# A change to a kernel

A Trainium2 kernel in Tile. Each change is traced through the code before it is run; then its result is given, and at the end why.

## The inputs

From the reference program:

~~~python
D_MODEL = 1024
BATCH = 1
SEQ = 512
DEPTH = 1
MIX_WIDTH = D_MODEL
GMLP_WIDTH = MIX_WIDTH // 2
RWKV_WIDTH = MIX_WIDTH - GMLP_WIDTH
HEAD_DIM = 64
GMLP_HEADS = GMLP_WIDTH // HEAD_DIM
RWKV_HEADS = RWKV_WIDTH // HEAD_DIM
CHUNK = 128
DECAY_LORA = 32
ICLR_LORA = 32
GATE_LORA = 96
RWKV_PROJ = 3 * RWKV_WIDTH + DECAY_LORA + ICLR_LORA + GATE_LORA
IN_WIDTH = 2 * GMLP_WIDTH + RWKV_PROJ
N_GROUPS = 4
EXPERTS_PER_GROUP = 8
N_EXPERTS = N_GROUPS * EXPERTS_PER_GROUP
TOP_K = 2
EXPERT_HIDDEN = 512
MOE_BLOCK = 128
RMS_EPS = 1e-6
LN_EPS = 1e-5
GN_EPS = 64e-5
DEPTH_2 = 2
PLE_DIM = 256
N_EVEN = (DEPTH_2 + 1) // 2
N_ODD = DEPTH_2 // 2
SSD_HEADS = 16
SSD_HEAD_DIM = 64
SSD_INNER = SSD_HEADS * SSD_HEAD_DIM
SSD_GROUPS = 2
SSD_HPG = SSD_HEADS // SSD_GROUPS
SSD_STATE = 128
SSD_CONV = 4
SSD_CHUNK = 128
SSD_XBC = SSD_INNER + 2 * SSD_GROUPS * SSD_STATE
SC_DIM = 1024
SC_CONV = 3
MIX_IN = SSD_INNER + SSD_XBC + SSD_HEADS + 3 * SC_DIM
MIX_OUT = SSD_INNER + SC_DIM
def setup_inputs(seed=0):
    out = dict(first_inputs(seed))
    for name, value in second_inputs(seed + 1).items():
        if name != "x":
            out[name + "_2"] = value
    return out
def setup_inputs(seed=0):
    import zlib
    import numpy as np
    out = dict(_drawn_inputs(seed))
    spreads = {}
    factors = {'ada_b': 4.974,
     'norm1_g': 3.462,
     'gmlp_ln_w': 7.621,
     'gmlp_ln_b': 29.05,
     'gmlp_bs': 3.46,
     'rwkv_w2': 6.962,
     'rwkv_a0': 2.727,
     'rwkv_k_k': 26.138,
     'rwkv_k_a': 5.449,
     'rwkv_gn_w': 27.071,
     'rwkv_gn_b': 46.335,
     'norm2_g': 3.524,
     'router_group_b': 8.0,
     'router_expert_b': 22.628,
     'ssd_conv_b_2': 8.0,
     'ssd_d_2': 4.399,
     'ssd_norm_w_2': 29.595,
     'b_qkv_2': 8.0,
     'attn_sinks_2': 8.0,
     'b_o_2': 5.052,
     'b_ple_gate_2': 8.0}
    for name, (base, spread) in spreads.items():
        noise = np.random.default_rng([zlib.crc32(name.encode()), seed]).standard_normal(out[name].shape)
        drawn = base * np.exp(spread * noise) if base else spread * noise
        out[name] = jnp.asarray(drawn.astype(out[name].dtype))
    for name, factor in factors.items():
        out[name] = (out[name] * factor).astype(out[name].dtype)
    return out
~~~

## The kernel

This version passes the check below. Parts that the changes do not touch are left out, as marked.

~~~python
import math
from contextlib import ExitStack
from itertools import zip_longest
import numpy as np
import concourse.bass as bass
import concourse.tile as tile
from concourse import mybir
F32 = mybir.dt.float32
F32R = mybir.dt.float32r
BF16 = mybir.dt.bfloat16
I32 = mybir.dt.int32
U32 = mybir.dt.uint32
AF = mybir.ActivationFunctionType
OP = mybir.AluOpType
AX = mybir.AxisListType
PSUM = bass.MemoryType.PSUM
T = 512
WT = 1024
D = 1024
DC = D // 128
E05 = math.exp(-0.5)
ALPHA = 4.0 ** 0.25
PV = {}
_pv_n = 0
def _pv(name, cols):
    global _pv_n
    PV[name] = (_pv_n, cols)
    _pv_n += cols
# ... lines 29 to 36 left out
NPV = _pv_n
_zr = 1024
WIN_GROUPS = [np.arange(_zr + 1536, _zr + 1664), np.arange(_zr + 1568, _zr + 1696)]
# ... lines 40 to 43 left out
WIN_HEAD = [((0, 1), range(4)), ((2, 3), range(4)), ((4,), range(8)), ((0, 1), range(4, 8)), ((2, 3), range(4, 8))]
WOUT_A = 6
def k_split(n, kk=8):
    return [min(WT // n, kk - k) for k in range(0, kk, WT // n)]
def pack_cols(w, groups):
    out = []
    for g in groups:
        k = 0
        for kt in k_split(len(g), w.shape[0] // 128):
            out.append(w[k * 128:(k + kt) * 128][:, g].reshape(kt, 128, len(g)).transpose(1, 0, 2).reshape(128, -1))
            k += kt
    return np.concatenate(out, axis=1)
CONST = {}
# ... lines 57 to 59 left out
    ph, q64 = p % 64, np.arange(64)[None, :]
# ... lines 61 to 92 left out
CONSTS = {n: _const_array(n) for n in ("c0", "c1", "c2", "c3")}
QPERM = np.concatenate([np.arange(64 * h, 64 * h + 64) for c_ in range(2) for i_ in range(4)
# ... lines 95 to 98 left out
    def pv(v):
        return np.asarray(v).reshape(-1, 128).T
# ... lines 101 to 148 left out
class Core:
    def __init__(self, tc, ctx, A):
        self.tc, self.nc, self.A, self.ctx = tc, tc.nc, A, ctx
        nc = self.nc
        pool = lambda **k: ctx.enter_context(tc.tile_pool(**k))
        self.cp = pool(name="cp", bufs=1)
        self.psx = None
        self.pvt = self.cp.tile([128, NPV], F32, name="pvt")
        nc.sync.dma_start(self.pvt, A["pv"])
        self.cst = {}
        self.const("c0", self.cp)
    def const(self, n, pool):
        self.cst[n] = pool.tile([128, CONSTS[n].shape[1]], F32, name="cst_" + n)
        self.nc.sync.dma_start(self.cst[n], self.A[n])
    def c(self, n):
        w, o, m = CONST[n]
        return self.cst[w][:, o:o + m]
    def pv(self, n, i=None):
        o, m = PV[n]
        return self.pvt[:, o:o + m] if i is None else self.pvt[:, o + i:o + i + 1]
    def open_x(self):
        self.xs = ExitStack()
        self.xp = self.xs.enter_context(self.tc.tile_pool(name="xp", bufs=1, side="right", reuse_waits="tile"))
        self.x = self.xp.tile([128, DC, T], F32, name="x")
    def close_x(self):
        self.xs.close()
    def banks(self, **n):
        if self.psx:
            self.psx.close()
        self.psx = ExitStack()
        self.ctx.push(self.psx)
        self.psp = {k: self.psx.enter_context(self.tc.tile_pool(name="ps_" + k, bufs=v, space=PSUM))
                    for k, v in n.items()}
    def weights(self, es, raw, hi, lo):
        self.raw, self.hip, self.lop = ([es.enter_context(self.tc.tile_pool(name=n, bufs=b, reuse_waits="tile"))]
                                        for n, b in (("raw", raw), ("hip", hi), ("lop", lo)))
    def mm(self):
        return self.psp["mm"].tile([128, T], F32, name="mm")
    def aux(self, tag="aux"):
        return self.psp[tag].tile([128, T], F32, name=tag)
    def wtile(self, pools, dt, name):
        return pools[0].tile([128, WT], dt, name=name)
    def load(self, src, kt, n):
        r = self.wtile(self.raw, F32, "raw")
        self.nc.sync.dma_start(r[:, :kt * n].rearrange("p (k n) -> p k n", k=kt), src)
        return r, kt, n
    def conv(self, r, kt, n):
        nc = self.nc
        m = kt * n
        hi, lo = self.wtile(self.hip, F32R, "whi"), self.wtile(self.lop, F32R, "wlo")
        nc.scalar.activation(hi[:, :m], r[:, :m], AF.Copy)
        nc.vector.tensor_tensor(lo[:, :m], r[:, :m], hi[:, :m], op=OP.subtract)
        return [(hi[:, i * n:(i + 1) * n], lo[:, i * n:(i + 1) * n]) for i in range(kt)]
    def prep(self, src, kt, n):
        return self.conv(*self.load(src, kt, n))
    def prep_cols(self, w, c0, n, k0=0, kn=None):
        kn = kn or w.shape[0] // 128
        per = WT // n
        out = []
        k = k0
        while k < k0 + kn:
            kt = min(per, k0 + kn - k)
            out += self.prep(w[k * 128:(k + kt) * 128, c0:c0 + n].rearrange("(k p) n -> p k n", p=128), kt, n)
            k += kt
        return out
    def mm3(self, ps, w, xh, xl, start, stop):
        nc = self.nc
        h, l = w
        nc.tensor.matmul(ps, h, xh, start=start, stop=False)
        nc.tensor.matmul(ps, h, xl, start=False, stop=False)
        nc.tensor.matmul(ps, l, xh, start=False, stop=stop)
    def split(self, src, xh, xl):
        self.nc.scalar.activation(xh, src, AF.Copy)
        self.nc.vector.tensor_tensor(xl, src, xh, op=OP.subtract)
    def linear(self, ws, x, evac, k_outer=False):
        n = ws[0][0].shape[1]
        nm = n // 128
        K = len(ws)
# ... lines 227 to 240 left out
    def rsqrt(self, v, r0, tmp=None):
        nc = self.nc
        nc.scalar.activation(r0, v, AF.Abs_reciprocal_sqrt)
        if tmp is None:
            nc.vector.tensor_tensor(v, v, r0, op=OP.mult)
            nc.vector.scalar_tensor_tensor(v, v, -0.5, r0, op0=OP.mult, op1=OP.mult)
        else:
            nc.scalar.activation(tmp, r0, AF.Square)
            nc.vector.scalar_tensor_tensor(v, v, -0.5, tmp, op0=OP.mult, op1=OP.mult)
        nc.vector.scalar_tensor_tensor(r0, v, 1.5, r0, op0=OP.add, op1=OP.mult)
        return r0
class Weave:
    HOP = 0.15
    def __init__(self, tc):
        self.tc = tc
        self.now, self.done, self.tasks, self.beats, self.free = 0.0, set(), [], [], dict(v=0.0, a=0.0)
    def add(self, name, gen, after=(), pace=None, lead=0.0):
        self.tasks.append(dict(name=name, gen=gen, after=set(after), ready=None, pace=pace, lead=lead))
    def beat(self, gen, start, period):
        self.beats.append([start, period, gen])
    def then(self, ops):
        at = self.now
        for op in ops.split():
            at = max(at + self.HOP, self.free[op[0]]) + float(op[1:])
            self.free[op[0]] = at
        return at + self.HOP if ops else at
    def run(self, until=None):
# ... lines 268 to 292 left out
    def end(self):
        for b in self.beats:
            for _ in b[2] or ():
                pass
def rms(K, t, xs):
    nc, c = K.nc, K.c
    ss = K.aux()
    for k in range(DC):
        sq = t(k % 2)
        nc.scalar.activation(sq, xs[k], AF.Square)
        nc.tensor.matmul(ss, c("ones"), sq, start=(k == 0), stop=(k == DC - 1))
    v = t(2)
    nc.vector.tensor_scalar(v, ss, 1.0 / D, 1e-6, op0=OP.mult, op1=OP.add)
    return K.rsqrt(v, t(3), t(0))
def first(K, dbg):
# ... lines 308 to 311 left out
    pool = lambda **k: es.enter_context(tc.tile_pool(**k))
    act = pool(name="act", bufs=8)
    er = ExitStack()
    rw = er.enter_context(tc.tile_pool(name="rw", bufs=1))
    rw2 = er.enter_context(tc.tile_pool(name="rw2", bufs=3))
    rt_ = ExitStack()
    rt = rt_.enter_context(tc.tile_pool(name="rt", bufs=2))
    t = lambda n: rt.tile([128, T], F32, name="s_" + n, bufs=2)
# ... lines 320 to 323 left out
    for h in range(2):
        for i in range(4):
            k = 4 * h + i
            xt = act.tile([128, T], F32, name="xl")
            nc.sync.dma_start(xt, A["xT"][128 * k:128 * k + 128, :])
            xin.append(xt)
    mod = K.cp.tile([128, 48], F32, name="mod")
    def ada_half(f):
        acc = rw.tile([128, 512], F32, name="acc")
# ... lines 333 to 354 left out
    def ada_steps(c0, n):
        acc = rw.tile([128, n], F32, name="acc")
# ... lines 357 to 370 left out
    def modulate(f):
        G = K.cp.tile([128, 4], F32, name=f"nG{f}")
        nc.vector.scalar_tensor_tensor(G, mod[:, 8 + 4 * f:12 + 4 * f], 1.0, pv("norm1_g")[:, 4 * f:4 * f + 4],
                                       op0=OP.add, op1=OP.mult)
        for i in range(4):
# ... lines 376 to 378 left out
            xh = act.tile([128, T], F32R, name="xh")
            xl = act.tile([128, T], F32R, name="xl")
# ... lines 381 to 390 left out
    def win_head(i):
        return K.prep(A["w_in"][:, i * WT:(i + 1) * WT].rearrange("p (k n) -> p k n", k=8), 8, 128)
    def win(g):
        n = len(WIN_GROUPS[g])
        ws, o = [], off[g]
        for kt in k_split(n):
            ws += K.prep(A["w_in"][:, o:o + kt * n].rearrange("p (k n) -> p k n", k=kt), kt, n)
            o += kt * n
        return ws
    def wout(m):
        if m < 8:
            o = m * WOUT_A * 128
            return K.prep(A["w_out_a"][:, o:o + WOUT_A * 128].rearrange("p (k n) -> p k n", k=WOUT_A), WOUT_A, 128)
        m -= 8
        return K.prep(A["w_out_b"][m * 128:(m + 1) * 128, None, :], 1, 1024)
# ... lines 406 to 408 left out
    AHEAD = 2
    def take():
        while todo and len(made) < AHEAD + 1:
            made.append(todo.pop(0)())
        return made.pop(0)
    omm = rw.tile([128, 14], F32, name="omm")
    o = PV["mu_l0"][0]
    nc.vector.tensor_scalar(omm, pvt[:, o:o + 14], -1.0, 1.0, op0=OP.mult, op1=OP.add)
    oka = rw.tile([128, 4], F32, name="oka")
    nc.vector.tensor_scalar(oka, pv("k_a"), -1.0, 1.0, op0=OP.mult, op1=OP.add)
    def shift(ps, out, name, i):
        col = PV[name][0] + i
        nc.scalar.activation(out, ps, AF.Copy, scale=omm[:, col - o:col - o + 1])
        nc.vector.scalar_tensor_tensor(out[:, 1:], ps[:, :T - 1], pvt[:, col:col + 1], out[:, 1:],
                                       op0=OP.mult, op1=OP.add)
    wa2 = rw.tile([64, 512], F32, name="wa2")
    nc.gpsimd.dma_start(wa2, A["wa2"])
    g2 = rw.tile([128, 512], F32, name="g2")
    nc.gpsimd.memset(g2[:32], 0.0)
    nc.gpsimd.dma_start(g2[32:], A["g2"])
    lx = rw.tile([128, T], F32, name="lx")
    lg = rw.tile([128, T], F32, name="lg")
    heads = [K.mm(), K.mm(), K.aux("inv"), K.aux("ix"), K.aux("it")]
    def head(ms, f, tiles):
        for i in range(4):
            for m in ms:
                w = tiles[m][i] if m < 4 else tiles[m][4 * f + i]
                K.mm3(heads[m], w, *h[4 * f + i], start=(f + i == 0), stop=(f + i == 4))
                yield
# ... lines 438 to 449 left out
    tiles = [t0[:4], t0[4:], t1[:4], t1[4:], tv]
# ... lines 451 to 456 left out
    Z = {}
    yT = {}
    keep = lambda n: rw2.tile([128, T], F32, name="q_" + n)
    for _ in head((2, 3, 4), 1, tiles):
        pass
    for m in range(3):
        Z[0, m] = rt.tile([128, T], F32, name="z_" + "rkv"[m])
        shift(heads[2 + m], Z[0, m], ("mu_r", "mu_k", "mu_v")[m], 0)
    def lin_pair(j):
        for m in range(3):
            ws = take()
            ps = K.mm()
            for k in range(8):
                K.mm3(ps, ws[k], *h[k], start=(k == 0), stop=(k == 7))
                if k < 7:
                    yield (0.64, "", "a0.95 v1.13") if k == 0 else (0.64, "")
            o = rt.tile([128, T], F32, name="z_" + "rkv"[m])
            shift(ps, o, ("mu_r", "mu_k", "mu_v")[m], j)
            Z[j, m] = o
            yield (0.64, "", "a0.57 v0.66") if m < 2 else (0.64, "a0.57 v0.66")
    c8 = lambda t: t.rearrange("p (c t) -> p c t", t=64)
    HS = (slice(0, 64), slice(64, 128))
    CC = [slice(i * 64, (i + 1) * 64) for i in range(8)]
    mb = lambda n, w=8: c(n)[:, None, :].to_broadcast([128, w, 64])
    ST = {}
    def prod(l, r, same=False, bank="aux"):
        ps = K.aux(bank)
        for cc in CC:
            for s in HS:
                nc.tensor.matmul(ps[s, cc], l[s, cc], r[s] if same else r[s, cc], start=True, stop=True)
        return ps
    def tok(src, o):
        ps = K.aux()
        for cc in CC:
            for s in HS:
                nc.tensor.matmul(ps[s, cc], src[s, cc], c("i64")[s], start=True, stop=True)
        nc.scalar.activation(o, ps, AF.Copy)
        return o
    def rwkv_a(j):
# ... lines 496 to 515 left out
        fc = rw2.tile([128, 8], F32, name="q_fc")
# ... lines 517 to 530 left out
        art = rw2.tile([128, 8, 2, 64], F32, name="q_art")
# ... lines 532 to 539 left out
        nt = rw.tile([128, T], F32, name="s_nt", bufs=2)
# ... lines 541 to 575 left out
        S = keep("S")
        nc.scalar.activation(S, prod(ktt, vt), AF.Copy)
        yield 1.28, "", "a0.5"
        U, y1 = keep("U"), rw2.tile([128, T], F32, name="q_y1", bufs=4)
# ... lines 580 to 584 left out
    def part(t, sz, w):
        return t.rearrange("p (c b u s) -> p c b u s", c=8, u=2, s=sz)[:, :, :, w, :]
    def rwkv_inv(j):
        nt = ST[j]["nt"]
        X, XT = rw.tile([128, T], F32, name="s_X"), keep("XT")
# ... lines 590 to 595 left out
        for sz in (2, 4, 8, 16, 32):
            P = rw.tile([128, T], F32, name="s_P")
# ... lines 598 to 634 left out
    def rwkv_out(j):
# ... lines 636 to 638 left out
        py = K.aux()
# ... lines 640 to 648 left out
        nc.vector.tensor_tensor(y, py, y, op=OP.add)
# ... lines 650 to 653 left out
        sq = rw.tile([128, T], F32, name="o_sq")
# ... lines 655 to 658 left out
        ri = K.rsqrt(sq, rw.tile([128, T], F32, name="o_ri"))
# ... lines 660 to 667 left out
    def gmlp_v(q):
        wv = take()
        for b in range(4):
# ... lines 671 to 680 left out
            if q == 0:
                vn.append(rw.tile([128, 512], F32, name="vn", bufs=4))
# ... lines 683 to 686 left out
            st = rw2.tile([128, 6], F32, name="gst")
            nc.vector.bn_stats(st, v)
            ag = rw2.tile([128, 2], F32, name="gag")
            nc.vector.bn_aggr(ag, st)
            sd = rw2.tile([128, 1], F32, name="gsd")
            nc.vector.tensor_scalar(sd, ag[:, 1:2], 1e-5, None, op0=OP.add)
            rs = K.rsqrt(sd, rw2.tile([128, 1], F32, name="grs"))
# ... lines 694 to 737 left out
    def fin(i, y):
        xh = act.tile([128, T], F32R, name="xh")
        xl = act.tile([128, T], F32R, name="xl")
        K.split(y, xh, xl)
        yT[i] = (xh, xl)
    def add_x(m, ps):
        nc.vector.scalar_tensor_tensor(K.x[:, m, :], ps, mod[:, 16 + m:17 + m], K.x[:, m, :], op0=OP.mult, op1=OP.add)
    def out_a():
        for m in range(8):
            ws = take()
            ps = K.mm()
            for k in range(WOUT_A):
                K.mm3(ps, ws[k], *yT[k], start=(k == 0), stop=(k == WOUT_A - 1))
                yield (0.64, "", "a0.95 v1.13") if k == 0 else (0.64, "")
            add_x(m, ps)
# ... lines 753 to 755 left out
        after = [DENSE[i - 1] for i in [DENSE.index(n)] if i] + dict(L2=["A0"], L3=["A1"], u=["A3"]).get(n, [])
# ... lines 757 to 782 left out
    def square():
        nc.tensor.matmul(K.ss, c("ones"), sqs[0], start=(len(done) == 0), stop=(len(done) == 7))
        done.append(sqs.pop(0))
    done = []
    for m in range(8):
# ... lines 788 to 794 left out
        sqs.append(rw.tile([128, T], F32, name="o_sq" if m % 2 else "o_ri"))
# ... lines 796 to 803 left out
DENSE = ["L1", "v0", "L2", "v1", "L3", "u"]
LEAD = dict(A=0.0, I=0.0, Q=15.5, O=16.8)
PACE = dict(L1=1.6, v0=0.91, L2=1.52, v1=3.16, L3=2.5, u=1.35, out=1.98)
BIG = 1.0e6
SLOTS = 2 * T
BLK = 96
MORE = 10
def moe(K, dbg):
    tc, nc, A = K.tc, K.nc, K.A
    c, pv, mod = K.c, K.pv, K.mod
    ET = mybir.EngineType
    K.mid = K.ctx.enter_context(tc.tile_pool(name="mid", bufs=1))
    es = ExitStack()
    K.weights(es, 6, 7, 7)
    pool = lambda **k: es.enter_context(tc.tile_pool(reuse_waits="tile", **k))
    mo = pool(name="mo", bufs=1)
    mo2 = pool(name="mo2", bufs=2)
    xsort = mo.tile([128, DC, SLOTS + BLK], F32, name="xsort")
# ... lines 822 to 825 left out
    rwt = mo.tile([128, DC, 36], F32, name="rwt")
    nc.gpsimd.dma_start(rwt, A["rw"].rearrange("(k p) n -> p k n", p=128))
    rbt = mo.tile([128, 1], F32, name="rbt")
    nc.gpsimd.dma_start(rbt[:36], A["rb"])
    one16, bef16 = mo.tile([128, 128], BF16, name="one16"), mo.tile([128, 128], BF16, name="bef16")
# ... lines 831 to 833 left out
    def weights(name, e):
        src = A["moe_" + name][e]
        if len(src.shape) == 3:
            src = src.rearrange("o k n -> (o k) n")
        src = src.rearrange("(p k) n -> p k n", p=128)
        kt = WT // src.shape[2]
        hs = []
        for k in range(0, src.shape[1], kt):
            hs += K.prep(src[:, k:k + kt, :], kt, src.shape[2])
        return hs
    raw0 = [K.load(gate0[:, k:k + 2, :], 2, 512) for k in range(0, 8, 2)]
    er = ExitStack()
    rt = er.enter_context(tc.tile_pool(name="rt", bufs=1, reuse_waits="tile"))
    h2 = rt.tile([128, DC, T], F32, name="h2")
    ps_l = K.mm()
    v = rt.tile([128, T], F32, name="n0")
    nc.vector.tensor_scalar(v, K.ss, 1.0 / D, 1e-6, op0=OP.mult, op1=OP.add)
    r = K.rsqrt(v, rt.tile([128, T], F32, name="n1"), rt.tile([128, T], F32, name="n2"))
    G = mo.tile([128, DC], F32, name="nG")
# ... lines 853 to 858 left out
    LT = rt.tile([36, T], F32, name="LT")
# ... lines 860 to 863 left out
    L = rt.tile([128, 4, 36], F32, name="L")
    nc.vector.tensor_copy(L.rearrange("p b n -> p (b n)"), ps_l[:, :144])
    for b in range(4):
        ht = rt.tile([128, D], F32, name="ht", bufs=2)
# ... lines 868 to 874 left out
    def sm(shape, dt=F32, p=None):
        n[0] += 1
        return (p or rt).tile([128] + shape, dt, name=f"r{n[0]}")
    V = nc.vector
    io = lambda name, m: c(name)[:, None, :].to_broadcast([128, 4, m])
    bc = lambda a, m: a[:, :, None].to_broadcast([128, 4, m])
    def first_max(x, m, iob):
        mx, eq, mn, oh = sm([4]), sm([4, m]), sm([4]), sm([4, m])
        V.tensor_reduce(mx, x, axis=AX.X, op=OP.max)
        V.tensor_tensor(eq, x, bc(mx, m), op=OP.is_equal)
        V.tensor_tensor(eq, eq, io(iob, m), op=OP.mult)
        V.tensor_reduce(mn, eq, axis=AX.X, op=OP.min)
        V.tensor_tensor(oh, io(iob, m), bc(mn, m), op=OP.is_equal)
        return mx, oh
# ... lines 889 to 911 left out
    E = [E2[:, 0], E2[:, 1]]
# ... lines 913 to 936 left out
    V.tensor_reduce(pos, tmp, axis=AX.X, op=OP.add)
    posi, pm, pb = sm([2, 4], I32), sm([2, 4], I32), sm([2, 4], I32)
    V.tensor_copy(posi, pos)
    V.tensor_scalar(pm, posi, 127, None, op0=OP.bitwise_and)
    V.tensor_scalar(pb, posi, 7, None, op0=OP.arith_shift_right)
    pmf, pbf = sm([2, 4]), sm([2, 4])
    V.tensor_copy(pmf, pm)
    V.tensor_copy(pbf, pb)
    ps_t = K.aux()
    for i in range(2):
        B = sm([4, 8])
        V.tensor_tensor(B, c("io16")[:, None, :8].to_broadcast([128, 4, 8]), bc(pbf[:, i, :], 8), op=OP.is_equal)
        V.tensor_tensor(B, B, bc(c("tok"), 8), op=OP.mult)
        for b in range(4):
            R = rt.tile([128, 128], F32, name="R", bufs=3)
            V.tensor_scalar(R, c("io128"), pmf[:, i, b:b + 1], None, op0=OP.is_equal)
            nc.tensor.matmul(ps_t[:, :8], R, B[:, b, :], start=(i == 0 and b == 0), stop=(i == 1 and b == 3))
    tki = sm([8], I32)
    V.tensor_copy(tki, ps_t[:, :8])
    rank = sm([2, 4], p=mo)
    V.tensor_tensor(tmp, E2, both(rk3[:, :4, :]), op=OP.mult)
    V.tensor_reduce(rank, tmp, axis=AX.X, op=OP.add)
    yrow = sm([2, 4], p=mo)
    V.tensor_scalar(yrow[:, 0, :], c("tok"), 1.0, None, op0=OP.add)
    V.tensor_scalar(yrow[:, 1, :], c("tok"), float(T + 1), None, op0=OP.add)
    wtk = sm([2, 4], p=mo)
    V.tensor_copy(wtk, wt)
    ps_y = K.aux()
    for i in range(2):
        for b in range(4):
            R = rt.tile([128, 128], F32, name="R", bufs=3)
            V.tensor_scalar(R[:, :BLK], c("io128")[:, :BLK], rank[:, i, b:b + 1], None, op0=OP.is_equal)
            B = rt.tile([128, 64], F32, name="B2", bufs=3)
            V.tensor_scalar(B[:, :32], E[i][:, b, :], yrow[:, i, b:b + 1], None, op0=OP.mult)
            V.tensor_scalar(B[:, 32:], E[i][:, b, :], wt[:, i, b:b + 1], None, op0=OP.mult)
            nc.tensor.matmul(ps_y[:BLK, :64], R[:, :BLK], B, start=(i == 0 and b == 0), stop=(i == 1 and b == 3))
    def rows_of(ps, m, mk):
        f, yi, w = mk("f", [m]), mk("yi", [m], I32), mk("w", [m])
        f, yi, w, ps = f[:BLK], yi[:BLK], w[:BLK], ps[:BLK]
        V.tensor_scalar(f, ps[:, :m], 0.5, BIG, op0=OP.is_lt, op1=OP.mult)
        V.tensor_tensor(f, f, ps[:, :m], op=OP.add)
        V.tensor_scalar(yi, f, -1.0, None, op0=OP.add)
        V.tensor_copy(w, ps[:, m:2 * m])
        return yi, w
    yi, ws = rows_of(ps_y, 32, lambda _, sh, dt=F32: sm(sh, dt, p=mo))
    for r in raw0:
        wg0 += K.conv(*r)
    V.memset(xsort[:, :, SLOTS:], 0.0)
    x0 = [mo.tile([128, DC, BLK], F32R, name=n_) for n_ in ("x0h", "x0l")]
    for s in range(8):
        xg = h2.rearrange("p k t -> p (k t)")[:, s % 4 * D:s % 4 * D + D]
        nc.gpsimd.indirect_dma_start(out=xg, out_offset=None, in_=h2d,
                                     in_offset=bass.IndirectOffsetOnAxis(ap=tki[:, s:s + 1], axis=0))
        xv = xg.rearrange("p (f k) -> p k f", k=8)
        for q in range(2):
            ps = K.aux()
            for i in range(4):
                nc.tensor.transpose(ps[:, i * 128:(i + 1) * 128], xv[:, 4 * q + i, :], c("ident"))
            o = xsort[:, 4 * q:4 * q + 4, s * 128:(s + 1) * 128]
            ps = ps.rearrange("p (k t) -> p k t", k=4)
            if s == 0:
                K.split(ps[:, :, :BLK], x0[0][:, 4 * q:4 * q + 4, :], x0[1][:, 4 * q:4 * q + 4, :])
            (nc.scalar.copy if q else V.tensor_copy)(o, ps)
    nx, qe, qs = sm([32], p=mo), sm([32], p=mo), sm([32], p=mo)
    V.tensor_scalar(nx, cnt, BLK + 0.5, None, op0=OP.is_gt)
    for lim in range(2 * BLK, T, BLK):
        V.scalar_tensor_tensor(nx, cnt, lim + 0.5, nx, op0=OP.is_gt, op1=OP.add)
    V.tensor_tensor_scan(qe, nx, zero32, 0.0, op0=OP.add, op1=OP.add)
    V.tensor_tensor(qs, qe, nx, op=OP.subtract)
    nxi = sm([1], I32, p=mo)
    V.tensor_copy(nxi, qe[:, 31:32])
    E32 = [sm([4, 32], p=mo) for _ in range(2)]
    for i in range(2):
        nc.gpsimd.tensor_copy(E32[i], E[i])
    E = E32
    er.close()
    wk = pool(name="wk", bufs=2)
    pl = pool(name="pl", bufs=1)
    def lin(ps, xh, xl, ww, n0=0):
        for k in range(len(ww)):
            wh, wl = ww[k]
            wh, wl = wh[:, n0:n0 + 512], wl[:, n0:n0 + 512]
            nc.tensor.matmul(ps, xh[:, k, :], wh, start=(k == 0), stop=False)
            nc.tensor.matmul(ps, xl[:, k, :], wh, start=False, stop=False)
            nc.tensor.matmul(ps, xh[:, k, :], wl, start=False, stop=(k == len(ww) - 1))
    def gated(e, start, wg=None):
        if start is None:
            xh, xl = x0
        else:
            xh = wk.tile([128, DC, BLK], F32R, name="exh")
            xl = wk.tile([128, DC, BLK], F32R, name="exl")
            K.split(xsort[:, :, bass.ds(start, BLK)], xh, xl)
        pg, pu = K.mm()[:BLK], K.mm()[:BLK]
        lin(pg, xh, xl, wg or weights("gate", e))
        g = wk.tile([BLK, 512], F32, name="eg")
        nc.scalar.activation(g, pg, AF.Silu)
        lin(pu, xh, xl, weights("up", e))
        V.tensor_tensor(g, g, pu, op=OP.mult)
        return g
    def turned(g):
        gv = g.rearrange("p (f k) -> p k f", k=4)
        pt = K.aux()
        for k in range(4):
            nc.tensor.transpose(pt[:, k * BLK:(k + 1) * BLK], gv[:, k, :], c("ident")[:BLK, :BLK])
        hh = wk.tile([128, 4, BLK], F32R, name="ehh")
        hl = wk.tile([128, 4, BLK], F32R, name="ehl")
        K.split(pt[:, :4 * BLK].rearrange("p (k t) -> p k t", k=4), hh, hl)
        return hh, hl
    def down(e, hh, hl, yi, w):
        wd = weights("down", e)
        y = wk.tile([BLK, D], F32, name="ey")
        for q in range(2):
            pd = K.aux()[:BLK]
            lin(pd, hh, hl, wd, q * 512)
            nc.scalar.activation(y[:, q * 512:(q + 1) * 512], pd, AF.Copy, scale=w)
        nc.gpsimd.indirect_dma_start(out=yd, out_offset=bass.IndirectOffsetOnAxis(ap=yi, axis=0),
                                     in_=y, in_offset=None, bounds_check=2 * T - 1, oob_is_err=False)
    def overflow(total):
        eo = ExitStack()
        ov = eo.enter_context(tc.tile_pool(name="ov", bufs=1))
        om = lambda n, shape, dt=F32: ov.tile([128] + shape, dt, name="o_" + n)
        ge, lt_, t8 = om("ge", [16, 32]), om("lt", [16, 32]), om("t8", [16, 32])
        q3 = c("io16")[:, :, None].to_broadcast([128, 16, 32])
        b3 = lambda t: t[:, None, :].to_broadcast([128, 16, 32])
        V.tensor_tensor(ge, q3, b3(qe), op=OP.is_ge)
        eqf, stf = om("eqf", [16]), om("stf", [16])
        V.tensor_reduce(eqf, ge, axis=AX.X, op=OP.add)
        V.tensor_scalar(eqf, eqf, 31.0, None, op0=OP.min)
        V.tensor_tensor(lt_, q3, b3(qs), op=OP.is_ge)
        V.tensor_tensor(ge, lt_, ge, op=OP.subtract)
        V.tensor_tensor(t8, q3, b3(qs), op=OP.subtract)
        V.tensor_scalar(t8, t8, 1.0, float(BLK), op0=OP.add, op1=OP.mult)
        V.tensor_tensor(t8, t8, b3(st), op=OP.add)
        V.tensor_tensor(t8, t8, ge, op=OP.mult)
        V.tensor_reduce(stf, t8, axis=AX.X, op=OP.add)
        eqi, sqi = om("eqi", [16], I32), om("sqi", [16], I32)
        V.tensor_copy(eqi, eqf)
        V.tensor_copy(sqi, stf)
        qt, pl_ = om("qt", [2, 4]), om("pl", [2, 4])
        blk, tmp = om("blk", [2, 4]), om("tmp", [4, 32])
        V.tensor_scalar(blk, rank, BLK - 0.5, None, op0=OP.is_gt)
        for lim in range(2 * BLK, T, BLK):
            V.scalar_tensor_tensor(blk, rank, lim - 0.5, blk, op0=OP.is_gt, op1=OP.add)
        V.scalar_tensor_tensor(pl_, blk, -float(BLK), rank, op0=OP.mult, op1=OP.add)
        for i in range(2):
            V.tensor_tensor(tmp, E[i], qs[:, None, :].to_broadcast([128, 4, 32]), op=OP.mult)
            V.tensor_reduce(qt[:, i, :], tmp, axis=AX.X, op=OP.add)
        V.tensor_tensor(qt, qt, blk, op=OP.add)
        V.tensor_scalar(blk, blk, 0.5, None, op0=OP.is_gt)
        V.tensor_tensor(qt, qt, blk, op=OP.mult)
        V.tensor_scalar(qt, qt, -1.0, None, op0=OP.add)
        ps = K.aux()
        for i in range(2):
            for b in range(4):
                R, B = om("R", [BLK]), om("B", [32])
                V.tensor_scalar(R, c("io128")[:, :BLK], pl_[:, i, b:b + 1], None, op0=OP.is_equal)
                V.tensor_scalar(B[:, :16], c("io16"), qt[:, i, b:b + 1], yrow[:, i, b:b + 1], op0=OP.is_equal, op1=OP.mult)
                V.tensor_scalar(B[:, 16:], c("io16"), qt[:, i, b:b + 1], wtk[:, i, b:b + 1], op0=OP.is_equal, op1=OP.mult)
                nc.tensor.matmul(ps[:BLK, :32], R, B, start=(i == 0 and b == 0), stop=(i == 1 and b == 3))
        yq, wq = rows_of(ps, 16, om)
        with tc.For_i(0, total, 1) as q:
            why = "blocks and experts are counted on the chip"
            e = nc.values_load(eqi[0:1, bass.ds(q, 1)], engines=(ET.SP,), min_val=0, max_val=31,
                               skip_runtime_bounds_check_because=why)
            start = nc.values_load(sqi[0:1, bass.ds(q, 1)], engines=(ET.Activation, ET.DVE), min_val=0, max_val=SLOTS,
                                   skip_runtime_bounds_check_because=why)
            y1, w1 = om("y1", [1], I32), om("w1", [1])
            y1, w1 = y1[:BLK], w1[:BLK]
            V.tensor_copy(y1, yq[:, bass.ds(q, 1)])
            V.tensor_copy(w1, wq[:, bass.ds(q, 1)])
            e = bass.ds(e, 1)
            down(e, *turned(gated(e, start)), y1, w1)
        eo.close()
    hid = None
    for e in range(32):
        start = None
        if e:
            start = nc.values_load(sti[0:1, e:e + 1], engines=(ET.Activation, ET.DVE), min_val=0, max_val=SLOTS,
                                   skip_runtime_bounds_check_because="the starts are sums of the experts' counts")
        g = gated(e, start, None if e else wg0)
        if e:
            down(e - 1, *hid, yi[:, e - 1:e], ws[:, e - 1:e])
        hid = turned(g)
    down(31, *hid, yi[:, 31:], ws[:, 31:])
    K.ple = tc.dram_tile([2, D, T], F32, name="ple")
    def ple_parts(i):
        p = pl.tile([128, 2, T], F32, name="p")
        nc.sync.dma_start(p, A["pT"][i].rearrange("(k p) t -> p k t", p=128))
        ph, pl_ = pl.tile([128, 2, T], F32R, name="ph"), pl.tile([128, 2, T], F32R, name="pl")
        K.split(p, ph, pl_)
        return ph, pl_, [K.prep(A["w_ple"][i][k * 128:(k + 1) * 128, None, :], 1, D)[0] for k in range(2)]
    def ple(i, ph, pl_, wp):
        for m in range(8):
            ms = slice(m * 128, m * 128 + 128)
            ps = K.mm()
            for k in range(2):
                K.mm3(ps, (wp[k][0][:, ms], wp[k][1][:, ms]), ph[:, k, :], pl_[:, k, :], start=(k == 0), stop=(k == 1))
            o = pl.tile([128, T], F32, name="po", bufs=2)
            nc.scalar.activation(o, ps, AF.Copy)
            nc.gpsimd.dma_start(K.ple[i, ms, :], o)
    ple(0, *ple_parts(0))
    total = nc.values_load(nxi[0:1, 0:1], min_val=0, max_val=MORE,
                           skip_runtime_bounds_check_because="no more blocks lie beyond the experts' first")
    with tc.If(total > 0):
        overflow(total)
    rooms = xsort.rearrange("p k s -> p (k s)")
    ys = []
    for b in range(4):
        for i in range(2):
            o = (2 * b + i) * D
            ys.append(rooms[:, o:o + D])
            nc.sync.dma_start(ys[-1], yd[i * T + b * 128:i * T + (b + 1) * 128, :])
    parts1 = ple_parts(1)
    ss = K.mm()
    K.r = K.xp.tile([128, T], F32, name="r3")
    for b in range(4):
        y0, y1 = ys[2 * b:2 * b + 2]
        bs = slice(b * 128, (b + 1) * 128)
        V.tensor_tensor(y0, y0, y1, op=OP.add)
        for q in range(2):
            ps = K.aux()
            for i in range(4):
                nc.tensor.transpose(ps[:, i * 128:(i + 1) * 128], y0[:, (4 * q + i) * 128:(4 * q + i + 1) * 128],
                                    c("ident"))
            for i in range(4):
                k = 4 * q + i
                V.scalar_tensor_tensor(K.x[:, k, bs], ps[:, i * 128:(i + 1) * 128], mod[:, 40 + k:41 + k],
                                       K.x[:, k, bs], op0=OP.mult, op1=OP.add)
            sq = wk.tile([128, 4, 128], F32, name="eg")
            nc.scalar.activation(sq, K.x[:, 4 * q:4 * q + 4, bs], AF.Square)
            for i in range(4):
                nc.tensor.matmul(ss[:, bs], c("ones"), sq[:, i, :], start=(q == 0 and i == 0), stop=(q == 1 and i == 3))
        v = wk.tile([128, 128], F32, name="cv")
        V.tensor_scalar(v, ss[:, bs], 1.0 / D, 1e-6, op0=OP.mult, op1=OP.add)
        K.rsqrt(v, K.r[:, bs])
    ple(1, *parts1)
    es.close()
HALVES = (slice(0, T // 2), slice(T // 2, T))
class LayerNorm:
    def __init__(self, K, t):
        self.K, self.t = K, t
        self.s, self.q = t("s"), t("q")
        self.n = [0, 0]
    def add(self, x, half=None):
        nc = self.K.nc
        sl = slice(0, T) if half is None else HALVES[half]
        hs = (0, 1) if half is None else (half,)
        if self.n[hs[0]] == 0:
            nc.scalar.activation(self.s[:, sl], x[:, sl], AF.Copy)
            nc.scalar.activation(self.q[:, sl], x[:, sl], AF.Square)
        else:
            sq = self.t("sq")
            nc.scalar.activation(sq[:, sl], x[:, sl], AF.Square)
            nc.vector.tensor_tensor(self.s[:, sl], self.s[:, sl], x[:, sl], op=OP.add)
            nc.vector.tensor_tensor(self.q[:, sl], self.q[:, sl], sq[:, sl], op=OP.add)
        for h in hs:
            self.n[h] += 1
    def finish(self, half):
        K, nc = self.K, self.K.nc
        sl = HALVES[half]
        p1, p2 = K.aux(), K.aux()
        nc.tensor.matmul(p1[:, sl], K.c("ones"), self.s[:, sl], start=True, stop=True)
        nc.tensor.matmul(p2[:, sl], K.c("ones"), self.q[:, sl], start=True, stop=True)
        m, v = self.s[:, sl], self.q[:, sl]
        nc.scalar.activation(m, p1[:, sl], AF.Copy, scale=1.0 / D)
        sq = self.t("sq")[:, sl]
        nc.scalar.activation(sq, p1[:, sl], AF.Square, scale=1.0 / D)
        nc.vector.scalar_tensor_tensor(v, p2[:, sl], 1.0 / D, sq, op0=OP.mult, op1=OP.subtract)
        nc.vector.tensor_scalar(v, v, 0.0, 1e-5, op0=OP.max, op1=OP.add)
        self.m, self.r = m, K.rsqrt(v, self.t("r")[:, sl], sq)
    def apply(self, x, half, g, b, xh, xl):
        nc = self.K.nc
        sl = HALVES[half]
        x, xh, xl = x[:, sl], xh[:, sl], xl[:, sl]
        nc.vector.tensor_tensor(x, x, self.m, op=OP.subtract)
        nc.vector.tensor_tensor(x, x, self.r, op=OP.mult)
        nc.vector.tensor_scalar(x, x, g, b, op0=OP.mult, op1=OP.add)
        self.K.split(x, xh, xl)
def second(K, out, dbg=None):
    tc, nc, A = K.tc, K.nc, K.A
    c, pv, V = K.c, K.pv, nc.vector
    es = ExitStack()
    K.weights(es, 4, 7, 7)
    rows = K.mid.tile([128, 304], F32, name="rows2")
    r_ = A["rows2"]
    nc.gpsimd.dma_start(rows, bass.AP(tensor=r_.tensor, offset=r_.offset, ap=[[0, 128], [1, 304]]))
    dtb, alog, snk, bv = rows[:, 0:16], rows[:, 16:32], rows[:, 32:48], rows[:, 48:304]
    chunks = lambda: [K.x[:, k, :] for k in range(DC)]
    act = es.enter_context(tc.tile_pool(name="act", bufs=16, reuse_waits="tile"))
    pair = lambda: (act.tile([128, T], F32R, name="xh"), act.tile([128, T], F32R, name="xl"))
    eb = ExitStack()
    fp = eb.enter_context(tc.tile_pool(name="fn", bufs=1, reuse_waits="tile"))
    xs_ = chunks()
    x3 = []
    for k in range(DC):
        V.scalar_tensor_tensor(xs_[k], xs_[k], pv("final_g", k), K.r, op0=OP.mult, op1=OP.mult)
        xh, xl = pair()
        K.split(xs_[k], xh, xl)
        x3.append((xh, xl))
    xd = tc.dram_tile([D, T], F32, name="xd")
    for k in range(DC):
        nc.scalar.dma_start(xd[k * 128:(k + 1) * 128, :], xs_[k])
    eb.close()
    K.close_x()
    eb = ExitStack()
    sp = eb.enter_context(tc.tile_pool(name="ssd", bufs=1, reuse_waits="tile"))
    sp2 = eb.enter_context(tc.tile_pool(name="ssd2", bufs=2, reuse_waits="tile"))
    t1 = lambda n, m=T: sp.tile([128, m], F32, name="s_" + n)
    t2 = lambda n, m=T: sp2.tile([128, m], F32, name="s2_" + n)
    def group(c0, n=256):
        return K.prep_cols(A["w_mix"], c0, n)
    xf, Bf, Cf = [None] * 8, [None] * 2, [None] * 2
    def ev_conv(m):
        def ev(i, ps):
            j = m + i
            o = sp.tile([128, T], F32, name=f"s_xbc{j}")
            tmp = t2("cv")
            nc.scalar.activation(tmp, ps, AF.Identity, scale=pv("conv3", j), bias=pv("conv_b", j))
            for d in (1, 2, 3):
                V.scalar_tensor_tensor(tmp[:, d:], ps[:, :T - d], pv(f"conv{3 - d}", j), tmp[:, d:],
                                       op0=OP.mult, op1=OP.add)
            nc.scalar.activation(o, tmp, AF.Silu)
            if j < 8:
                xf[j] = o
            elif j < 10:
                Bf[j - 8] = o
            else:
                Cf[j - 10] = o
        return ev
    K.linear(group(1024 + 1024), x3, ev_conv(8), k_outer=True)
    K.linear(group(1024 + 1280), x3, ev_conv(10))
    wdr = t1("wdr", 128)
    nc.gpsimd.dma_start(wdr.rearrange("p (k n) -> p k n", n=16), A["w_dt"].rearrange("(k p) n -> p k n", p=128))
    wdh, wdl = sp.tile([128, 128], F32R, name="wdh"), sp.tile([128, 128], F32R, name="wdl")
    K.split(wdr, wdh, wdl)
    ps = K.mm()
    for k in range(DC):
        ks = slice(k * 16, k * 16 + 16)
        K.mm3(ps[:16], (wdh[:, ks], wdl[:, ks]), *x3[k], start=(k == 0), stop=(k == DC - 1))
    dtT = t1("ar")
    nc.scalar.activation(dtT[:16], ps[:16], AF.Copy)
    ps = K.mm()
    for b in range(4):
        nc.tensor.transpose(ps[:, b * 16:(b + 1) * 16], dtT[:16, b * 128:(b + 1) * 128], c("ident")[:16, :16])
    u = sp.tile([128, 4, 16], F32, name="d_u")
    V.tensor_tensor(u, ps[:, :64].rearrange("p (b h) -> p b h", b=4), dtb[:, None, :].to_broadcast([128, 4, 16]), op=OP.add)
    sm = lambda n: sp.tile([128, 4, 16], F32, name="d_" + n)
    fl = lambda t: t.rearrange("p b h -> p (b h)")
    y, z, w = sm("y"), sm("z"), sm("w")
    nc.scalar.activation(y, u, AF.Abs)
    nc.scalar.activation(y, y, AF.Exp, scale=-1.0)
    V.tensor_scalar(z, y, 2.0, None, op0=OP.add)
    V.reciprocal(z, z)
    V.tensor_tensor(z, z, y, op=OP.mult)
    V.tensor_tensor(w, z, z, op=OP.mult)
    V.tensor_scalar(y, w, 1.0 / 17, 1.0 / 15, op0=OP.mult, op1=OP.add)
    for i in range(13, 0, -2):
        V.tensor_tensor(y, y, w, op=OP.mult)
        V.tensor_scalar(y, y, 1.0 / i, None, op0=OP.add)
    V.tensor_tensor(y, y, z, op=OP.mult)
    V.tensor_scalar(u, u, 0.0, None, op0=OP.max)
    dt = sm("dt")
    V.scalar_tensor_tensor(dt, y, 2.0, u, op0=OP.mult, op1=OP.add)
    na = t1("na", 16)
    nc.scalar.activation(na, alog, AF.Exp)
    da = sm("da")
    V.scalar_tensor_tensor(da, dt, -1.0, na[:, None, :].to_broadcast([128, 4, 16]), op0=OP.mult, op1=OP.mult)
    ps = K.aux()
    nc.tensor.matmul(ps[:, :64], c("su"), fl(da), start=True, stop=True)
    acs = sm("acs")
    V.tensor_copy(fl(acs), ps[:, :64])
    ps = K.aux()
    nc.tensor.matmul(ps[:, :64], c("ones"), fl(da), start=True, stop=True)
    dec, dtd = sm("dec"), sm("dtd")
    V.tensor_tensor(fl(dtd), ps[:, :64], fl(acs), op=OP.subtract)
    nc.scalar.activation(fl(dec), ps[:, :64], AF.Exp)
    nc.scalar.activation(dtd, dtd, AF.Exp)
    V.tensor_tensor(dtd, dtd, dt, op=OP.mult)
    ps = K.aux()
    nc.tensor.matmul(ps[:64, :128], fl(da), c("su"), start=True, stop=True)
    ar = t1("ar2", 128)
    V.tensor_copy(ar[:64], ps[:64, :128])
    ard = tc.dram_tile([64, 128], F32, name="ard")
    nc.gpsimd.dma_start(ard, ar[:64])
    for m in range(0, 8, 2):
        K.linear(group(1024 + m * 128), x3, ev_conv(m))
    ysc = []
    def short(i0):
        wb, wc, wh = (group(2560 + o + i0 * 128) for o in (0, 1024, 2048))
        for i in range(2):
            j = i0 + i
            cut = lambda ws: [(a[:, i * 128:(i + 1) * 128], b[:, i * 128:(i + 1) * 128]) for a, b in ws]
            pp = {}
            K.linear(cut(wc), x3, lambda m, ps: pp.update(c=ps))
            a = t1("sc")
            nc.scalar.activation(a, pp["c"], AF.Copy)
            K.linear(cut(wh), x3, lambda m, ps: pp.update(h=ps))
            V.tensor_tensor(a, pp["h"], a, op=OP.mult)
            o = t1("so")
            nc.scalar.activation(o, a, AF.Copy, scale=pv("sc2", j))
            for d in (1, 2):
                V.scalar_tensor_tensor(o[:, d:], a[:, :T - d], pv(f"sc{2 - d}", j), o[:, d:], op0=OP.mult, op1=OP.add)
            K.linear(cut(wb), x3, lambda m, ps: pp.update(b=ps))
            V.tensor_tensor(o, pp["b"], o, op=OP.mult)
            xh, xl = pair()
            K.split(o, xh, xl)
            ysc.append((xh, xl))
    state = {}
    def ssd(b, g):
        bs = slice(b * 128, (b + 1) * 128)
        hs = slice(g * 8, g * 8 + 8)
        px = K.aux()
        for i in range(4):
            nc.tensor.transpose(px[:, i * 128:(i + 1) * 128], xf[4 * g + i][:, bs], c("ident"))
        p3 = px.rearrange("p (h d) -> p h d", d=64)
        h3 = lambda t: t.rearrange("p (h d) -> p h d", d=64)
        xdt = t2("xdt")
        V.tensor_tensor(h3(xdt), p3, dt[:, b, hs, None].to_broadcast([128, 8, 64]), op=OP.mult)
        ps = K.aux()
        nc.tensor.matmul(ps[:, :128], Bf[g][:, bs], Cf[g][:, bs], start=True, stop=True)
        cb = t2("cb", 128)
        V.tensor_tensor(cb, ps[:, :128], c("su"), op=OP.mult)
        row = sp.tile([128, 8, 128], F32, name="s2_row")
        nc.scalar.dma_start(row, bass.AP(tensor=ard.tensor, offset=ard.offset + (b * 16 + g * 8) * 128,
                                         ap=[[0, 128], [128, 8], [1, 128]]))
        M = sp.tile([128, 8, 128], F32, name="s2_M")
        for h in range(8):
            V.tensor_scalar(M[:, h, :], row[:, h, :], acs[:, b, g * 8 + h:g * 8 + h + 1], 0.0,
                            op0=OP.subtract, op1=OP.min)
        nc.scalar.activation(M, M, AF.Exp)
        V.tensor_tensor(M, M, cb[:, None, :].to_broadcast([128, 8, 128]), op=OP.mult)
        if b:
            nc.scalar.activation(row, row, AF.Exp)
            V.tensor_tensor(row, row, Cf[g][:, None, bs].to_broadcast([128, 8, 128]), op=OP.mult)
        py = K.aux()
        for h in range(8):
# ... lines 1373 to 1402 left out
        def ev(i, ps, m0):
            m = m0 + i
            sg = t2("cv")
            nc.scalar.activation(sg, ps, AF.Silu)
            V.tensor_tensor(xf[m], xf[m], sg, op=OP.mult)
            sq = t2("cv")
            nc.scalar.activation(sq, xf[m], AF.Square)
            if "a" not in acc:
                acc["a"] = t1("v")
                V.tensor_copy(acc["a"], sq)
            else:
                V.tensor_tensor(acc["a"], acc["a"], sq, op=OP.add)
# ... lines 1415 to 1430 left out
    lp = es.enter_context(tc.tile_pool(name="lp", bufs=1, reuse_waits="tile"))
    lp2 = es.enter_context(tc.tile_pool(name="lp2", bufs=2, reuse_waits="tile"))
    lt = lambda n: lp.tile([128, T], F32, name="l_" + n)
    lt2 = lambda n: lp2.tile([128, T], F32, name="l2_" + n)
    def cols(ws, m):
        return [(a[:, m * 128:(m + 1) * 128], b[:, m * 128:(m + 1) * 128]) for a, b in ws]
    def residual(ws, ys, m0, ln=None, scale=ALPHA, bias=None, k_outer=False):
        K.linear(ws, ys, lambda i, ps: add_to(m0 + i, ps, None, ln, scale, bias), k_outer)
    def add_to(m, ps, half, ln, scale, bias):
        sl = slice(0, T) if half is None else HALVES[half]
        x, ps = K.x[:, m, sl], ps[:, sl]
        if bias is not None:
            nc.scalar.activation(x, x, AF.Identity, scale=scale, bias=pv(bias, m))
            V.tensor_tensor(x, x, ps, op=OP.add)
        elif scale == 1.0:
            V.tensor_tensor(x, x, ps, op=OP.add)
        else:
            V.scalar_tensor_tensor(x, x, scale, ps, op0=OP.mult, op1=OP.add)
        if ln:
            ln.add(K.x[:, m, :], half)
# ... lines 1451 to 1463 left out
    def linear_halves(ws, xs):
        ps = [K.mm() for _ in ws]
        for hs in HALVES:
            for k in range(DC):
                for p, w in zip(ps, ws):
                    K.mm3(p[:, hs], w[k], xs[k][0][:, hs], xs[k][1][:, hs], start=(k == 0), stop=(k == DC - 1))
        return ps
    def ffn_ple(i, xs, last):
# ... lines 1472 to 1478 left out
                def ev(j, ps):
                    pp[j] = ps
                def fin(j):
                    sg, h = lt2("sg"), lt2("h")
                    nc.scalar.activation(sg, pp["g", j], AF.Silu)
                    V.tensor_tensor(h, sg, pp["u", j], op=OP.mult)
                    hid.append(pair())
                    K.split(h, *hid[-1])
# ... lines 1487 to 1504 left out
        def ev(m, ps):
            pl = lt2("h")
            nc.sync.dma_start(pl, K.ple[i, m * 128:(m + 1) * 128, :])
            g = lt2("sg")
            nc.scalar.activation(g, ps, AF.Sigmoid, bias=pv("b_pg", i * 8 + m))
# ... lines 1510 to 1529 left out
    ap = eq.enter_context(tc.tile_pool(name="at", bufs=1, reuse_waits="tile"))
    ap2 = eq.enter_context(tc.tile_pool(name="at2", bufs=2, reuse_waits="tile"))
    K.const("c3", ap)
    K.banks(mm=2, sc=2, pt=2, po=2)
    q = ap.tile([128, DC, T], F32, name="q")
    kk = ap.tile([128, 2, T], F32, name="kk")
    vv = ap.tile([128, 4, 256], F32, name="vv")
# ... lines 1537 to 1550 left out
    def attend(kc, b):
# ... lines 1552 to 1556 left out
        for s in range(2):
            hs = slice(s * 64, s * 64 + 64)
            for i0 in (0, 2):
# ... lines 1560 to 1564 left out
                P = lt2("sg").rearrange("p (i n) -> p i n", i=2)
                m = ap2.tile([128, 2], F32, name="pm")
# ... lines 1567 to 1570 left out
                nm, es_, sm_ = (ap2.tile([128, 2], F32, name=n_) for n_ in ("pn", "pe", "ps"))
# ... lines 1572 to 1586 left out
                PT = lt2("h")
# ... lines 1588 to 1599 left out
    def queries(kc):
        for g in range(2):
            m0 = kc * 4 + 2 * g
            K.linear(K.prep_cols(A["w_qkv"], m0 * 128, 256), xs,
                     lambda m, ps: nc.scalar.activation(q[:, m0 + m, :], ps, AF.Identity, bias=pv("b_q", m0 + m)))
    os_ = []
    def attended(kc):
        for b in range(4):
            attend(kc, b)
        for m in range(4 * kc, 4 * kc + 4):
            os_.append(pair())
            K.split(q[:, m, :], *os_[-1])
# ... lines 1612 to 1625 left out
def model(tc, A, out):
    with ExitStack() as ctx:
        K = Core(tc, ctx, A)
        first(K, None)
        moe(K, None)
        second(K, out)
def kernel(**inputs):
# ... lines 1633 to 1636 left out
    for name, a in lay_out(inputs).items():
        arrays[f"in_{name}_dram"] = a
        A[name] = nc.dram_tensor(f"in_{name}_dram", a.shape, mybir.dt.from_np(a.dtype), kind="ExternalInput").ap()
    out = nc.dram_tensor("out_0_dram", (D, T), F32, kind="ExternalOutput").ap()
# ... lines 1641 to 1645 left out
~~~

## The check

Each version is built for the chip and then run in the instruction-level simulator with its race detector on. The run must end, and the outputs must be finite and agree with the reference within bounds. A version can fail by a data race, a semaphore race, a deadlock, NaN or inf, wrong values, a read of memory that it has not written, or a refusal by the build. The simulator fills memory that was never written with NaN and refuses most reads of bytes that still belong to an earlier tile. Tile gives a tile its slot at its first write; tiles of one tag take their slots in the order in which the code first writes them, while other ready work may be reordered; a deadlock over slots is found when the kernel is built. The race detector takes semaphore waits and drains, with what follows from them, as order. Queue order serves between TensorE's matmuls and transposes, except in the row-tile case below; on another engine it does not order a compute instruction's write after an earlier compute instruction's read, whatever the distance. It also counts as data races, when nothing orders them, two engines on one PSUM bank and 32-partition quadrant, reads included; two matmuls from different row tiles of one tiling mode into one bank and quadrant; and two Pool instructions in which different Q7 cores both read or both write the same 16 partitions, the cores being counted from each operand's start partition. A wait on an engine's compute instruction covers its earlier compute instructions. Most reads of SBUF or PSUM bytes last written under another tensor's name are refused, padding included.

## Change 1, to the kernel above

~~~diff
--- before.py
+++ after.py
@@ -1134,7 +1134,7 @@
             o = pl.tile([128, T], F32, name="po", bufs=2)
             nc.scalar.activation(o, ps, AF.Copy)
             nc.gpsimd.dma_start(K.ple[i, ms, :], o)
-    ple(0, *ple_parts(0))
+    parts0 = ple_parts(0)
     total = nc.values_load(nxi[0:1, 0:1], min_val=0, max_val=MORE,
                            skip_runtime_bounds_check_because="no more blocks lie beyond the experts' first")
     with tc.If(total > 0):
@@ -1169,6 +1169,7 @@
         v = wk.tile([128, 128], F32, name="cv")
         V.tensor_scalar(v, ss[:, bs], 1.0 / D, 1e-6, op0=OP.mult, op1=OP.add)
         K.rsqrt(v, K.r[:, bs])
+    ple(0, *parts0)
     ple(1, *parts1)
     es.close()
 HALVES = (slice(0, T // 2), slice(T // 2, T))
~~~

### Trace

1. The diff, hunk by hunk.
   - Hunk 1: `ple(0, *ple_parts(0))` becomes `parts0 = ple_parts(0)`. The preparation stays in front of the `If`. It touches tags p, ph and pl (pool `pl`, bufs=1), and two tiles each of raw, whi and wlo.
   - Hunk 2: `ple(0, *parts0)` is added after the residual loop, in front of `ple(1, *parts1)`. It touches PSUM tag mm, tag po (bufs=2) and the DRAM tile `K.ple[0]`.

2. Lifetimes of the parts0 tiles. `K.split(p, ph, pl_)` writes ph0 by ScalarE and pl0 by VectorE. `K.prep(..., 1, D)` runs twice, with kt·n = 1024 = WT, so it takes two whi and two wlo tiles. All six are last read by the `mm3` calls in `ple(0)`, which now come after the `If` and the loop over b.

3. Can `overflow` still get weights with two of seven whi/wlo slots held? Each trip prepares gate (8 k-chunks of 512, two per tile, 4 tiles), up (4) and down (4 k-chunks of 1024, 4 tiles). Five slots remain.
   - Gate takes four and up's first takes the fifth.
   - Up's second waits for gate tile 0, whose six `lin` matmuls need only gate tile 0, xh, xl and pg.
   - Up's third and fourth, then down's four, follow as earlier tiles finish.
   - No `lin` needs more than one weight tile for a given matmul, and accumulation goes in k order. No raw tile stays held after `conv`.

   Five slots therefore suffice, on the first trip and the tenth.

4. Is the content of parts0 safe across the loop? The six tiles remain live because their readers come later, so the loop's tiles take other slots. The overflow code names its own tiles: its `pl_` comes from pool `ov` under "o_pl", and `parts0` is a Python tuple that nothing rebinds. Nothing in `overflow` writes them.

5. The sharp place: `parts1 = ple_parts(1)` is still issued before `ple(0, *parts0)`, and ph, pl have one slot each. ph1's first write, `nc.scalar.activation(xh, src, AF.Copy)`, must wait until ph0 is released, after the last of the `ple(0)` matmuls that follow it in the code. Is that a cycle? The needs of `ple(0)`, one by one:
   - ph0, pl0, wp0: written before the `If`.
   - mm slots: earlier in that tag comes `ss = K.mm()`. Its matmuls need `sq`, which needs K.x, the transposes and the ys DMAs from yd. Its last reader is `V.tensor_scalar(v, ss[:, bs], ...)` at b = 3. None reads ph1 or pl1.
   - po: no po tile precedes `ple(0)`'s, and each is freed by its own gpsimd DMA.

   The wait runs from ph1 to `ple(0)` and from there to ss, and never back.

6. ScalarE is a FIFO, so would a blocked ph1 split hold up `sq` or the po copies behind it? It would if it were queued first. But a slot is given at first write, and other ready work may be placed ahead while the tag has no free slot. Within a tag the order is fixed: ph0 before ph1, and pl0 before pl1. Squares and po copies have other tags. The ph1 write and the `ple(0)` matmuls both lie after the `If`, so its discrete block does not separate them. The schedule with `ple(0)` first and the second split afterwards exists; what is lost is overlap.

7. The rest of parts1. p1's DMA waits for p0's split readers, which precede the `If`. Its weights bring whi and wlo to 2 + 2 = 4 of 7. With ph1 late, only `ple(1)` waits, and no mm or po tile of `ple(0)` comes after one of `ple(1)`.

8. PSUM and bits. Each `ple(0)` output is its own mm tile, with `start=(k == 0)` on k = 0 and `stop` on k = 1. By the Trainium skill's PSUM page, a start clears the bits of the whole bank in the written quadrants. ss lies in a bank of its own while live, so its partial sums are untouched. The number of mm banks is in an unseen line; one at a time is enough for `ple(0)` once ss is free.

9. Consumers. `K.ple[0]` is written by `nc.gpsimd.dma_start(K.ple[i, ms, :], o)`, still before `es.close()`, and is read in `second` by `nc.sync.dma_start(pl, K.ple[i, m * 128:...])`. The DRAM tile is tracked, so the read waits for its write. Operands, shapes and arithmetic equal the former ones, and space does not grow.

10. Weighing. The riskiest new access is the write of ph1 and pl1 into single slots whose old contents have readers later in the code. It closes on `ple(0, *parts0)` standing ahead of `ple(1, *parts1)`, with no input of `ple(0)` derived from parts1. The remaining risk is a slot deadlock, should the blocked split be queued in code order. The forecast is a pass.

Verdict before the run: it passes the check (chance of passing: 64 in 100).

### Result

The version deadlocked.

~~~text
DeadlockException: Deadlock detected!
Tile ph_10845 (needed by I-10847, InstActivation from kernel.py::221) is waiting for a slot of tag 'ph' (without tag= or offset=, a tile's tag is its name) of pool 'pl' (bufs=1); all of that tag's slots are held by ph_10521.
Tile whi_10672 (needed by I-10544, BassTileConditionalBlock from kernel.py::1140) is waiting for a slot of tag 'whi' (without tag= or offset=, a tile's tag is its name) of pool 'hip' (bufs=7); only 2 of that tag's slots are held (by whi_10527, whi_10533), but this control-flow block can't start until as many are free as its body uses.
If the tiles on a line above must be live at the same time, raise bufs= for their tag or give some of them another tag.
  line 1642, in kernel: with tile.TileContext(nc) as tc:
~~~

## Trying a fix

The second line of the message is the root: the conditional block cannot start until as many whi slots are free as its body uses. whi_10527 and whi_10533 are the two weight tiles of `ple_parts(0)`. Hunk 1 leaves them live over the `If`, their last readers being in the moved `ple(0, *parts0)`. The body prepares 4 + 4 + 4 tiles, so it likely asks for all 7, and 5 are free. `ple(0)` follows the block in its mm tag through `ss`, which needs the yd rows, so neither moves. ph_10845 waits for ph_10521, whose last readers are also in `ple(0)`. Without raising bufs= or giving tiles another tag, a repair that keeps `ple(0)` behind the block must take weights behind the block, wlo included, and write the second ph and pl after the first's readers. Preparing weights inside `ple` keeps the deferral and the early split.

~~~diff
--- before.py
+++ after.py
@@ -1125,6 +1125,7 @@
         ph, pl_ = pl.tile([128, 2, T], F32R, name="ph"), pl.tile([128, 2, T], F32R, name="pl")
         K.split(p, ph, pl_)
-        return ph, pl_, [K.prep(A["w_ple"][i][k * 128:(k + 1) * 128, None, :], 1, D)[0] for k in range(2)]
-    def ple(i, ph, pl_, wp):
+        return ph, pl_
+    def ple(i, ph, pl_):
+        wp = [K.prep(A["w_ple"][i][k * 128:(k + 1) * 128, None, :], 1, D)[0] for k in range(2)]
         for m in range(8):
             ms = slice(m * 128, m * 128 + 128)
@@ -1147,5 +1148,4 @@
             ys.append(rooms[:, o:o + D])
             nc.sync.dma_start(ys[-1], yd[i * T + b * 128:i * T + (b + 1) * 128, :])
-    parts1 = ple_parts(1)
     ss = K.mm()
     K.r = K.xp.tile([128, T], F32, name="r3")
@@ -1171,5 +1171,5 @@
         K.rsqrt(v, K.r[:, bs])
     ple(0, *parts0)
-    ple(1, *parts1)
+    ple(1, *ple_parts(1))
     es.close()
 HALVES = (slice(0, T // 2), slice(T // 2, T))
~~~

No raw, whi or wlo tile now lives across the `If`; p, ph and pl do, but its body takes none of those tags. After the block each `ple` takes two of seven weight slots, and ph1 and pl1 come behind all readers of ph0 and pl0. Space and arithmetic do not grow. The remaining risk is another tile rule of the block that the message hid, or an order among the rotating tags; both look small. Chance of passing: 88 in 100.

The patched version passed the check.

The run confirms the patch, though not on a chip: it cures the fault, with `ple(0)` still behind the loop. It gives up the early weights of both calls and the second split's place before the loop. That last move was not tested alone. "write the second ph and pl after the first's readers" is no "must": that wait closes no cycle once the block can start. "p, ph and pl do" is false of p0, whose two readers precede the block.

## Why change 1 failed

The rule is stated for `whi` by the message itself: this control-flow block can't start until as many of that tag's slots are free as its body uses, so here slots that would come free during the body do not count. The message prints no number: twelve `whi` tiles pass through the body, the tag has seven slots to ask for, and the five left were too few. Before the change, `ple(0, *ple_parts(0))` stood whole in front of the `If`. Its matmuls could finish there and release both weight tiles before the block.

On a chip. The build stops while the instructions are being ordered, so no program exists and nothing reaches a chip.

The trace in hindsight. Step 3 asked the right question and closed it wrongly: "Five slots therefore suffice, on the first trip and the tenth." It let up and down tiles take slots one by one as gate tiles finished. That holds for straight-line code, but it was assumed without checking that a conditional block gets its slots in the same way. The code shows `with tc.If(total > 0):` around `overflow(total)`, with two tiles held across it and twelve `whi` tiles in its body.

Step 5 listed the needs of `ple(0)` and found that the wait runs "never back". It set `ss` in front but left out the block itself, whose `mm` tiles also come first and whose slots parts0 withholds.

Steps 6 and 10 put the remaining risk on the blocked split into the single `ph` slot. The message does print that wait, but as a consequence: its release lies in `ple(0)`, which is stuck behind the block. Step 6's claim that the schedule with `ple(0)` first "exists" is false for this version, because `ple(0)` must follow the block and the block cannot start. The count of 4 of 7 in step 7 is right.

To carry over. When a change lets tiles stay live across a control-flow block such as this `tc.If`, compare the slots left in each tag with the slots that the whole body uses, because the block must have them before it starts. Then check whether the release of the held tiles lies behind the block.
